# A change to a kernel

A Trainium2 kernel in Tile for eight cores. Each change is traced through the code before it is run; then its result is given, and at the end why.

## The inputs

From the reference program:

~~~python
D_MODEL = 1024
BATCH = 1
SEQ = 256
DEPTH = 2
GRID_W = 64
SSM_WIDTH = D_MODEL
SSM_GROUP = 16
SSM_GROUPS = SSM_WIDTH // SSM_GROUP
SSM_STATE = 64
SSM_DIRS = 2
LOG_STEP_MIN = math.log(1e-3)
LOG_STEP_MAX = math.log(1e-1)
N_HEADS = 16
N_KV_HEADS = 4
HEAD_DIM = D_MODEL // N_HEADS
Q_PER_KV = N_HEADS // N_KV_HEADS
ROPE_AXIS_DIM = HEAD_DIM // 2
ROPE_THETA = 10000.0
ATTN_BLOCK = 128
QKV_WIDTH = (N_HEADS + 2 * N_KV_HEADS) * HEAD_DIM
D_FF = ((8 * D_MODEL // 3 + 127) // 128) * 128
N_EXPERTS = 8
TOP_K = 2
D_FF_EXPERT = 7 * D_MODEL // 2
N_EVEN = (DEPTH + 1) // 2
N_ODD = DEPTH // 2
NORM_EPS = 1e-6
kernel_name = "hybrid_s5_axial_gqa_moe_encoder"
~~~

The reference program's inputs, by name, type and shape, before any split over the cores:

~~~text
x: bfloat16 [1, 256, 1024]
norm_gains: bfloat16 [2, 4, 1024]
ssm_w_in: bfloat16 [1, 1024, 1024]
ssm_lambda_re: bfloat16 [1, 2, 64, 64]
ssm_lambda_im: bfloat16 [1, 2, 64, 64]
ssm_log_step: bfloat16 [1, 2, 64]
ssm_b_re: bfloat16 [1, 2, 64, 64, 16]
ssm_b_im: bfloat16 [1, 2, 64, 64, 16]
ssm_c_re: bfloat16 [1, 2, 64, 16, 64]
ssm_c_im: bfloat16 [1, 2, 64, 16, 64]
ssm_d: bfloat16 [1, 1024]
ssm_w_glu: bfloat16 [1, 1024, 1024]
ssm_w_out: bfloat16 [1, 1024, 1024]
ffn_w_gate: bfloat16 [1, 1024, 2816]
ffn_w_up: bfloat16 [1, 1024, 2816]
ffn_w_down: bfloat16 [1, 2816, 1024]
attn_w_qkv: bfloat16 [1, 1024, 1536]
attn_q_gain: bfloat16 [1, 64]
attn_k_gain: bfloat16 [1, 64]
attn_w_out: bfloat16 [1, 1024, 1024]
moe_w_router: bfloat16 [1, 1024, 8]
moe_w_gate: bfloat16 [1, 8, 1024, 3584]
moe_w_up: bfloat16 [1, 8, 1024, 3584]
moe_w_down: bfloat16 [1, 8, 3584, 1024]
~~~

## The kernel

This version passes the check below. Parts that the changes do not touch are left out, as marked.

~~~python
import math
from contextlib import nullcontext
import numpy as np
import concourse.bass as bass
from concourse import mybir
F32 = mybir.dt.float32
F16 = mybir.dt.float16
BF = mybir.dt.bfloat16
ACT = mybir.ActivationFunctionType
OP = mybir.AluOpType
AX = mybir.AxisListType
ALL = ("core_a", "core_b", "hbm")
GROUPS = [list(range(8))]
EPS = 1e-6
TWO_PI = 6.283184
NS = (96, 104, 112, 120, 128, 136, 144, 152, 160, 176, 192, 224, 256)
def input_shard_spec():
    return {
        "ssm_w_in": (None, None, ALL),
        "ssm_lambda_re": (None, None, ALL, None),
        "ssm_lambda_im": (None, None, ALL, None),
        "ssm_log_step": (None, None, ALL),
        "ssm_b_re": (None, None, ALL, None, None),
        "ssm_b_im": (None, None, ALL, None, None),
        "ssm_c_re": (None, None, ALL, None, None),
        "ssm_c_im": (None, None, ALL, None, None),
        "ssm_d": (None, ALL),
        "ssm_w_glu": (None, None, ALL),
        "ssm_w_out": (None, None, ALL),
        "ffn_w_gate": (None, None, ALL),
        "ffn_w_up": (None, None, ALL),
        "ffn_w_down": (None, None, ALL),
        "attn_w_out": (None, None, ALL),
        "moe_w_gate": (None, ALL, None, None),
        "moe_w_up": (None, ALL, None, None),
        "moe_w_down": (None, ALL, None, None),
    }
def _tables():
    eye = np.eye(128)
    ones = np.ones((128, 128))
    blk = np.kron(np.eye(2), np.ones((64, 64)))
    rot = np.zeros((128, 128))
    for m in range(0, 128, 2):
        rot[m + 1, m] = -1.0
        rot[m, m + 1] = 1.0
    j = np.arange(256)
    t = (j % 32) * 8 + j // 32
    row, col = t // 64, t % 64
    freqs = 10000.0 ** (-np.arange(0, 32, 2, dtype=np.float64) / 32)
    ang = np.concatenate([row[:, None] * freqs, col[:, None] * freqs], axis=1)
    d = (np.arange(128) % 64) // 2
    cosT = np.cos(ang)[:, d].T
    sinT = np.sin(ang)[:, d].T
    mask = np.kron(np.eye(8), np.ones((16, 1)))
    tri = np.triu(np.ones((128, 128)), 1)
    iota = np.tile(np.concatenate([np.arange(256), np.array(NS[:-1]) + 0.5]), (128, 1))
    half = np.concatenate([eye, ones, blk, rot, cosT, sinT, mask, tri, iota], axis=1).astype(np.float16)
    k8 = np.arange(8)
    c32 = np.arange(32)
    fwd_s, bwd_s = 8 - k8, k8 + 1
    fwd_o, bwd_o = k8, 7 - k8
    fa = np.concatenate([fwd_s - 8, fwd_o, [1], 8 * c32])
    ba = np.concatenate([bwd_s - 8, bwd_o, [1], 8 * (31 - c32)])
    fm = np.concatenate([fwd_s, fwd_o, [1]])
    bm = np.concatenate([bwd_s, bwd_o, [1]])
    f = np.concatenate([fa, fm])
    b = np.concatenate([ba, bm])
    expo = np.concatenate([np.tile(f, (64, 1)), np.tile(b, (64, 1))], axis=0)
    full = np.concatenate([eye, expo], axis=1).astype(np.float32)
    return half, full
def kernel(tc, ins, outs):
    nc = tc.nc
    out = outs[0]
    V, S, T, G = nc.vector, nc.scalar, nc.tensor, nc.gpsimd
# ... lines 75 to 77 left out
    pid = nc.sync.partition_id()
    ctx = []
    def pool(name, bufs=1, side="left"):
        cm = tc.sbuf_pool(name=name, bufs=bufs, side=side)
        ctx.append(cm)
        return cm.__enter__()
    base = pool("base")
    cur = [base]
    def tl(shape, dtype, name, p=None, tag=None):
        return (p or cur[0]).tile(shape, dtype, name=name, tag=tag or name)
    def open_pool(name):
        cm = tc.sbuf_pool(name=name, bufs=1, side="right", reuse_waits="tile")
        cur[0] = cm.__enter__()
        return cm
    hs = pool("hs", 2)
    agp = pool("agp", 2)
    ep1 = pool("e1", 3)
    ep1_cm = ctx[-1]
    wp_cm = tc.sbuf_pool(name="weights", bufs=1, side="right")
    wp = wp_cm.__enter__()
    ph1 = open_pool("ph1")
    wm_cm = tc.psum_pool(name="psW", bufs=1)
    wmp = wm_cm.__enter__()
    ps_cm = tc.psum_pool(name="psA", bufs=7)
    psp = ps_cm.__enter__()
    cnt = [0]
    def ps(shape, dtype=F32):
        cnt[0] += 1
        return psp.tile(shape, dtype, name=f"ps{cnt[0]}", tag="bank")
# ... lines 107 to 118 left out
    ident = half[:, 0:128]
    ones = half[:, 128:256]
# ... lines 121 to 125 left out
    tri = half[:, 1032:1160]
    iota = half[:, 1160:1416]
    lims = half[:, 1416:1416 + len(NS) - 1]
# ... lines 129 to 138 left out
    for i, nm in enumerate(("ssm_b_re", "ssm_b_im")):
        for d in range(2):
            nc.sync.dma_start(out=bt[64 * d:64 * d + 64, i], in_=ins[nm][0, d].rearrange("g p s -> p g s"))
    for i, nm in enumerate(("ssm_c_re", "ssm_c_im")):
        nc.sync.dma_start(out=ct[:, i], in_=ins[nm][0].rearrange("d g s p -> (g s) d p"))
    dsk = tl([128, 1], BF, "dsk")
    G.dma_start(out=dsk[:], in_=ins["ssm_d"][0].rearrange("(p o) -> p o", o=1))
# ... lines 146 to 157 left out
    wqkv = tl([128, 8, 320], BF, "wqkv", wp)
    wq_d = ins["attn_w_qkv"][0].rearrange("(k p) n -> p k n", p=128)
    nc.sync.dma_start(out=wqkv[:, :, 0:128], in_=wq_d[:, :, bass.ds(pid * 128, 128)])
    kvh = pid // 2
    for dst in (128, 192):
        nc.sync.dma_start(out=wqkv[:, :, dst:dst + 64], in_=wq_d[:, :, bass.ds(kvh * 64 + 1024, 64)])
    nc.sync.dma_start(out=wqkv[:, :, 256:320], in_=wq_d[:, :, bass.ds(kvh * 64 + 1280, 64)])
    qkg = tl([128, 2], BF, "qkg", wp)
    for i, nm in enumerate(("attn_q_gain", "attn_k_gain")):
        for d in range(2):
            G.dma_start(out=qkg[64 * d:64 * d + 64, i:i + 1], in_=ins[nm][0].rearrange("(p o) -> p o", o=1))
    w_ao = tl([128, 8, 128], BF, "w_ao", wp)
    nc.sync.dma_start(out=w_ao[:], in_=ins["attn_w_out"][0].rearrange("(k p) n -> p k n", p=128))
    w_rt = tl([128, 8, 8], BF, "w_rt", base)
    nc.sync.dma_start(out=w_rt[:], in_=ins["moe_w_router"][0].rearrange("(k p) n -> p k n", p=128))
    experts = []
    def alloc_chunk(c, p):
        wg = p.tile([128, 2, 8, 512], BF, name=f"wg{c}", tag="wg")
        wd = p.tile([128, 4, 1024], BF, name=f"wd{c}", tag="wd")
        experts.append((wg, wd))
    def load_piece(n, after=None):
        c, j = n // 3, n % 3
        wg, wd = experts[c]
        cs = slice(512 * c, 512 * c + 512)
        if j < 2:
            dst = wg[:, j]
            src = ins[("moe_w_gate", "moe_w_up")[j]][0, 0, :, cs]
            first = wg[0:1, j, 0, 0:1]
        else:
            dst = wd[:]
            src = ins["moe_w_down"][0, 0, cs]
            first = wd[0:1, 0, 0:1]
        if after is not None and lead[0] is None:
            V.tensor_copy(first, after)
        with tc.issue_after(lead[0].ins) if lead[0] is not None else nullcontext():
            d = nc.sync.dma_start(out=dst, in_=src.rearrange("(k p) n -> p k n", p=128))
        if after is not None:
            lead[0] = d
    def load_pieces(lo, hi, after):
        lead[0] = None
        for n in range(lo, hi):
            load_piece(n, after)
    lead = [None]
    for c in range(3):
        alloc_chunk(c, ep1)
    for n in range(3):
        load_piece(n)
    S.preload_act_table_set("natural_log_exp_and_others")
    eps = tl([128, 1], F32, "eps", base)
    V.memset(eps[:], EPS)
    identb = tl([128, 128], BF, "identb", base)
    V.tensor_copy(identb[:], ident)
    onesb = tl([128, 128], BF, "onesb", base)
    V.memset(onesb[:], 1.0)
    def gain(l, i):
        o = (l * 4 + i) * 8
        return gT[:, o:o + 8]
    pidv = nc.vector.partition_id()
    def table(name, *after):
        if not after:
            S.preload_act_table_set(name)
            return
        with tc.issue_after(after[-1].ins):
            S.preload_act_table_set(name)
    def rsqrt_mean(dst, src, n, bias=None):
        S.activation(dst, src, ACT.Ln, bias=eps[:] if bias is None else bias, scale=1.0 / n)
        return S.activation(dst, dst, ACT.Exp, scale=-0.5)
    wbank = wmp.tile([128, 512], F32, name="wbank", tag="w")
    def warm(n, after):
        with tc.issue_after(after.ins):
            for _ in range(n):
                T.matmul(wbank[:], lhsT=ident, rhs=half[:, 0:512], start=True, stop=True)
    def spread(r, name, dtype=F16, tag="spread"):
        d = tl([128, 2, 128], dtype, "d" + name, tag=tag + ("b" if dtype == BF else ""))
        for t in range(2):
            V.tensor_scalar(d[:, t], ident, r[:, t:t + 1], None, OP.mult)
        return d
    def bcast(r, name, permute=False):
        d = spread(r, name)
        p = ps([128, 256])
        T.matmul(p[:], lhsT=ones, rhs=d[:].rearrange("p t c -> p (t c)"), start=True, stop=True)
        o = tl([128, 256], F16, "o" + name)
        if permute:
            S.copy(o[:].rearrange("p (t c) -> p t c", t=8), p[:].rearrange("p (c t) -> p t c", t=8))
        else:
            S.copy(o[:], p[:])
        return o
    def allgather(mine, name, width=256):
        every = agp.tile([128, 8, width], F16, name=name, tag="ag")
        with tc.collective(replica_groups=GROUPS, shared_outs=[every[:]], sems=1) as cc:
            (recv,) = cc.sems
            inc = cc.remote_dma_broadcast_einops(every[:], mine, remote_sem=recv, repeat="R p f -> S p R f")
            cc.wait_inc(recv, inc, acquire=[every[:]])
        return every
    NST = 4
    def prepare_send(hT, name):
        hown = tl([128, 256], F16, "hown" + name, tag="hown")
        V.tensor_copy(hown[:].unsqueeze(1), hT[:, bass.ds(pidv, 1), :])
        sq = tl([128, NST, 256], BF, "sq" + name, tag="sqs")
        V.tensor_tensor(sq[:, 3], hown[:], hown[:], OP.mult)
        return hown, sq
    def send(pm, l, i, prep, name):
        hown, sq = prep
        g = gown[:, l * 4 + i:l * 4 + i + 1]
        pay = tl([128, 256], F16, "pay" + name, tag="pay")
        V.tensor_scalar(pay[:], pm, g, None, OP.mult)
        S.activation(sq[:, 0], pm, ACT.Square)
        V.tensor_tensor(sq[:, 1], pay[:], hown[:], OP.mult)
        V.tensor_tensor(sq[:, 2], pay[:], pay[:], OP.mult)
        pst_ = ps([128, NST, 2])
        for j in (3, 1, 2, 0):
            for t in range(2):
                st_i = T.matmul(pst_[:, j, t:t + 1], lhsT=sq[:, j, 128 * t:128 * t + 128], rhs=onesb[:, 0:1], start=True, stop=True)
        warm(7, st_i)
        stv = pst_[:].rearrange("p a b -> p (a b)")
        pb = tl([128, 4 * NST], F16, "pstat" + name, tag="pstat")
        hl = pb[:].bitcast(BF)
        V.tensor_copy(hl[:, 0:2 * NST], stv)
        V.tensor_tensor(hl[:, 2 * NST:], stv, hl[:, 0:2 * NST], OP.subtract)
        every = agp.tile([128, 8, 256], F16, name="ag" + name, tag="ag")
        stats = tl([128, 8, 4 * NST], F16, "sg" + name, base)
        with tc.collective(replica_groups=GROUPS, shared_outs=[every[:], stats[:]], sems=2) as cc:
            s0, s1 = cc.sems
            i0 = cc.remote_dma_broadcast_einops(every[:], pay[:], remote_sem=s0, repeat="R p f -> S p R f")
            i1 = cc.remote_dma_broadcast_einops(stats[:], pb[:], remote_sem=s1, repeat="R p f -> S p R f")
            cc.wait_inc(s0, i0, acquire=[every[:]])
            cc.wait_inc(s1, i1, acquire=[stats[:]])
        return every, stats
    def receive(evs, hT, name):
        ev, stats = evs
        st = tl([128, NST, 2], F32, "st" + name, tag="st_")
        V.tensor_reduce(st[:].rearrange("p a b -> p (a b)"), stats[:].bitcast(BF).rearrange("p r (h q) -> p q r h", h=2), AX.XY, OP.add)
        r1 = tl([128, 2], F32, "r1" + name, tag="r1_")
        rsqrt_mean(r1[:], st[:, 0], 1024)
        rB = bcast(r1, "rB" + name)
        hn = hs.tile([128, 8, 256], F16, name="h" + name, tag="h")
        tmp = tl([128, 8, 256], F16, "tmp" + name, tag="tmp")
        for eng, a, b in ((V, 0, 2), (G, 6, 8), (V, 2, 4), (V, 4, 6)):
            eng.tensor_tensor(tmp[:, a:b], ev[:, a:b, 0:256], rB[:].unsqueeze(1).to_broadcast([128, b - a, 256]), OP.mult)
            eng.tensor_tensor(hn[:, a:b], tmp[:, a:b], hT[:, a:b], OP.add)
        a_ = tl([128, 2], F32, "a" + name, tag="a_")
        V.tensor_tensor(a_[:], st[:, 2], r1[:], OP.mult)
        V.scalar_tensor_tensor(a_[:], st[:, 1], 2.0, a_[:], OP.mult, OP.add)
        V.tensor_tensor(a_[:], a_[:], r1[:], OP.mult)
        ms = tl([128, 2], F32, "ms" + name, tag="ms_")
        V.tensor_tensor(ms[:], a_[:], st[:, 3], OP.add)
        r2 = tl([128, 2], F32, "r2" + name, base)
        r2_i = rsqrt_mean(r2[:], ms[:], 1024)
        return hn, ms, r2, r2_i
    ssx = tl([128, 2], F32, "ssx")
    junk = tl([128, 1024], BF, "junk")
    xT = hs.tile([128, 8, 256], F16, name="xT", tag="h")
# ... lines 310 to 332 left out
    LR, LI, LRS, W = (prm[:, i, :] for i in range(4))
# ... lines 334 to 339 left out
    MAGIC = 12582912.0
# ... lines 341 to 343 left out
    table("trig_and_small", mag_i)
    def turns(dst, lo, n, name):
        a = tl([128, 2, 8, n], F32, "an" + name)
        V.tensor_tensor(a[:, 0], wr[:].unsqueeze(2).to_broadcast([128, 8, n]),
                        expA[:, lo:lo + n].unsqueeze(1).to_broadcast([128, 8, n]), OP.mult)
        V.tensor_scalar(a[:, 1], a[:, 0], 0.25, None, OP.add)
        r = tl([128, 2, 8, n], F32, "rn" + name)
        V.tensor_scalar(r[:], a[:], MAGIC, MAGIC, OP.add, OP.subtract)
        V.tensor_tensor(a[:], a[:], r[:], OP.subtract)
        return S.activation(dst, a[:], ACT.Sin, scale=TWO_PI)
# ... lines 354 to 359 left out
    pwx = tl([128, 2, 2, 8, 8, 16], F16, "pwx")
    def expand(m):
        for i in (1, 0):
            r = S.copy(pwx[:, m, i], pw[:, i, :, 8 * m:8 * m + 8].unsqueeze(3).to_broadcast([128, 8, 8, 16]))
        return r
# ... lines 365 to 422 left out
    V.transpose(ut[:].rearrange("p a t s -> p t a s"), u16[:].rearrange("p (t a s) -> p t a s", t=8, a=2))
    def mul(e, m, i, src, j, name):
        t = tl([128, 8, 8, 16], F16, name)
        for g in (0, 4):
            e.tensor_tensor(t[:, g:g + 4], pwx[:, m, i, g:g + 4], src[:, j, g:g + 4].unsqueeze(2).to_broadcast([128, 4, 8, 16]), OP.mult)
        return t
# ... lines 429 to 442 left out
        for hf in range(2):
# ... lines 444 to 511 left out
    py = ps([128, 256])
# ... lines 513 to 524 left out
        T.matmul(o, lhsT=pcs[:, 0, g, :], rhs=ore[:, g], start=True, stop=False, tile_position=pos)
        T.matmul(o, lhsT=psn[:, 1, g, :], rhs=ore[:, g], start=False, stop=False, tile_position=pos)
        T.matmul(o, lhsT=psn[:, 0, g, :], rhs=noim[:, g], start=False, stop=False, tile_position=pos)
# ... lines 528 to 544 left out
    wrf = w_rt[:].bitcast(F16)
# ... lines 546 to 552 left out
    th = tl([128, 256], F16, "th")
    th_i = S.activation(th[:], pg[:], ACT.Tanh, scale=0.5)
    g2 = tl([128, 256], F16, "g2")
    V.scalar_tensor_tensor(g2[:], th[:], 1.0, gh[:], OP.add, OP.mult)
    table("natural_log_exp_and_others", th_i)
    gB = allgather(g2[:], "agB")
    pm = ps([128, 256])
# ... lines 560 to 562 left out
    ph1.__exit__(None, None, None)
    ph2 = open_pool("ph2")
    h1, _, r1, r1_i = receive(mx, xT, "1")
    load_pieces(3, 5, h1[0:1, 0, 0:1])
    table("silu_and_others", r1_i)
    actE = tl([128, 3, 8, 256], F16, "actE")
    afs = []
    for m in range(3):
        mw = 128 if m < 2 else 96
        pg2 = ps([128, 2, 256])
        for j in range(2):
            for k in range(8):
                T.matmul(pg2[0:mw, j], lhsT=wguf[:, k, j, 128 * m:128 * m + mw], rhs=h1[:, k, :], start=k == 0, stop=k == 7)
        if m == 0:
            r1 = bcast(r1, "rF")
            with tc.issue_after(r1_i.ins):
                for k in range(8):
                    S.activation(wqf[:, k], wqkv[:, k], ACT.Copy, scale=gain(1, 0)[:, k:k + 1])
                V.tensor_tensor(wrf, w_rt[:], gain(1, 2).unsqueeze(2).to_broadcast([128, 8, 8]), OP.mult)
            prep2 = prepare_send(h1, "2")
        gu = tl([128, 2, 256], F32, f"gu{m % 2}")
        V.tensor_tensor(gu[0:mw], pg2[0:mw], r1[0:mw].unsqueeze(1).to_broadcast([mw, 2, 256]), OP.mult)
        sl = tl([128, 256], F16, f"sl{m % 2}")
        sl_i = S.activation(sl[0:mw], gu[0:mw, 0], ACT.Silu)
        af = tl([128, 256], F16, f"af{m}")
        if mw < 128:
            V.memset(af[96:128], 0.0)
        V.tensor_tensor(af[0:mw], sl[0:mw], gu[0:mw, 1], OP.mult)
        afs.append(af)
    with tc.collective(replica_groups=GROUPS, shared_outs=[actE[:, m] for m in range(3)], sems=3) as cc:
        incs = [cc.remote_dma_broadcast_einops(actE[:, m], afs[m][:], remote_sem=cc.sems[m], repeat="R p f -> S p R f") for m in range(3)]
# ... lines 594 to 596 left out
    for m in range(3):
        mw = 128 if m < 2 else 96
        for s in range(8):
            T.matmul(pf[:], lhsT=wdn[0:mw, s, m, :], rhs=actE[0:mw, m, s, :], start=m == 0 and s == 0, stop=m == 2 and s == 7)
    table("natural_log_exp_and_others", sl_i)
    fx = send(pf[:], 0, 3, prep2, "2")
    h2, ms2, r2, _ = receive(fx, h1, "2")
    load_pieces(5, 9, h2[0:1, 0, 0:1])
    prep3 = prepare_send(h2, "3")
    e2 = tl([128, 2], F32, "e2t")
    V.tensor_scalar(e2[:], ms2[:], 64 * EPS / 1024, 64 * EPS * EPS, OP.mult, OP.add)
    de = spread(e2, "de", BF)
    qkgf = tl([128, 2], F32, "qkgf")
# ... lines 610 to 645 left out
    scale = 1.0 / 8.0
# ... lines 647 to 653 left out
        psc = ps([128, 2, 256])
# ... lines 655 to 679 left out
    o16 = tl([128, 256], F16, "o16")
    S.copy(o16[:], po[:])
    oA = allgather(o16[:], "agE")
    pa = ps([128, 256])
    for k in range(8):
        T.matmul(pa[:], lhsT=w_ao[:, k, :], rhs=oA[:, k, :], start=k == 0, stop=k == 7)
    ax = send(pa[:], 1, 1, prep3, "3")
    h3, _, r3, _ = receive(ax, h2, "3")
    ph2.__exit__(None, None, None)
    wp_cm.__exit__(None, None, None)
    ep3 = tc.sbuf_pool(name="e3", bufs=4, side="left", reuse_waits="tile")
    ctx.append(ep3)
    ep3p = ep3.__enter__()
    for c in range(3, 7):
        alloc_chunk(c, ep3p)
    ph3 = open_pool("ph3")
    hnat = agp.tile([128, 2, 1024], F16, name="hnat", tag="ag")
    plg = ps([128, 2, 8])
    for t in range(2):
        for k in range(8):
            T.matmul(plg[:, t], lhsT=h3[:, k, 128 * t:128 * t + 128], rhs=wrf[:, k, :], start=k == 0, stop=k == 7)
    for t in range(2):
        p = ps([128, 1024], F16)
        for k in range(8):
            T.transpose(p[:, 128 * k:128 * k + 128], h3[:, k, 128 * t:128 * t + 128], ident)
        S.copy(hnat[:, t], p[:])
    gow = tl([128, 2], F32, "gownr")
    lg = tl([128, 2, 8], F32, "lg")
    top = tl([128, 2, 8], F32, "top")
    nm = tl([128, 2], F32, "nm")
    ee = tl([128, 2, 8], F32, "ee")
    em = tl([128, 2, 8], F32, "em")
    se = tl([128, 2], F32, "se")
    V.tensor_tensor(lg[:], plg[:], r3[:].unsqueeze(2).to_broadcast([128, 2, 8]), OP.mult)
    for t in range(2):
        V.max(top[:, t], lg[:, t])
    mk = tl([128, 2, 8], F32, "mk")
    V.tensor_tensor(mk[:], lg[:], top[:, :, 1:2].to_broadcast([128, 2, 8]), OP.is_ge)
    mown = tl([128, 2], F16, "mown")
    V.tensor_copy(mown[:].unsqueeze(2), mk[:, :, bass.ds(pidv, 1)])
    prk = ps([128, 3])
    T.matmul(prk[:, 0:1], lhsT=tri, rhs=mown[:, 0:1], start=True, stop=True)
    T.matmul(prk[:, 1:2], lhsT=ones, rhs=mown[:, 0:1], start=True, stop=False)
    T.matmul(prk[:, 1:2], lhsT=tri, rhs=mown[:, 1:2], start=False, stop=True)
    T.matmul(prk[:, 2:3], lhsT=ones, rhs=mown[:, 0:1], start=True, stop=False)
    T.matmul(prk[:, 2:3], lhsT=ones, rhs=mown[:, 1:2], start=False, stop=True)
    rk = tl([128, 3], F32, "rk")
    V.tensor_copy(rk[:], prk[:])
    mr = tl([128, 2], F32, "mr")
    V.tensor_tensor(mr[:], mown[:], r3[:], OP.mult)
    vi = tl([1, len(NS) - 1], F32, "vi")
    vs = tl([1, 1], F32, "vs")
    V.scalar_tensor_tensor(vi[:], lims[0:1], rk[0:1, 2:3], ones[0:1, 0:len(NS) - 1], OP.is_lt, OP.mult, accum_out=vs[:])
    vx = tl([1, 1], mybir.dt.int32, "vx")
    V.tensor_copy(vx[:], vs[:])
    sel = tl([128, 2, 256], F16, "sel")
    for t in range(2):
        V.tensor_scalar(sel[:, t], iota, rk[:, t:t + 1], mr[:, t:t + 1], OP.is_equal, OP.mult)
    hg = tl([128, 8, 256], F16, "hg")
    for kp in range(4):
        pgt = ps([128, 2, 256])
        for i in range(2):
            k = 2 * kp + i
            for t in range(2):
                T.matmul(pgt[:, i], lhsT=hnat[:, t, 128 * k:128 * k + 128], rhs=sel[:, t], start=t == 0, stop=t == 1)
            if kp % 2:
                S.activation(hg[:, k], pgt[:, i], ACT.Copy, scale=gain(1, 2)[:, k:k + 1])
            else:
                V.tensor_scalar(hg[:, k], pgt[:, i], gain(1, 2)[:, k:k + 1], None, OP.mult)
    V.tensor_scalar(nm[:], top[:, :, 0], -1.0, None, OP.mult)
    for t in range(2):
        ee_i = S.activation(ee[:, t], lg[:, t], ACT.Exp, bias=nm[:, t:t + 1])
    V.tensor_tensor(em[:], mk[:], ee[:], OP.mult)
    V.tensor_reduce(se[:], em[:], AX.X, OP.add)
    V.reciprocal(se[:], se[:])
    V.tensor_tensor(gow[:].unsqueeze(2), em[:, :, bass.ds(pidv, 1)], se[:].unsqueeze(2), OP.mult)
    gsel = tl([128, 2, 256], F16, "gsel", tag="sel")
    for t in range(2):
        V.tensor_scalar(gsel[:, t], iota, rk[:, t:t + 1], gow[:, t:t + 1], OP.is_equal, OP.mult)
    gT_ = tl([128, 2, 256], F16, "gTs")
    mo = hs.tile([128, 8, 8, 32], F16, name="mo", tag="h")
    table("silu_and_others", ee_i)
    load_pieces(9, 21, h3[0:1, 0, 0:1])
    engs = [mybir.EngineType.PE, mybir.EngineType.Activation, mybir.EngineType.DVE, mybir.EngineType.SP]
    vreg = {}
    for en, h in zip(engs, (nc.tensor, nc.scalar, nc.vector, nc.sync)):
        vreg[en] = h.value_load(vx[0:1, 0:1], min_val=0, max_val=len(NS) - 1)
    ps_cm.__exit__(None, None, None)
    wm_cm.__exit__(None, None, None)
    acc_cm = tc.psum_pool(name="psAcc", bufs=1)
    accp = acc_cm.__enter__()
    gu_cm = tc.psum_pool(name="psGU", bufs=4)
    gup = gu_cm.__enter__()
    ap_cm = tc.sbuf_pool(name="act", bufs=2, side="right")
    apool = ap_cm.__enter__()
    for arm in tc.Switch(vreg, len(NS)):
        N = NS[arm]
        acc = [accp.tile([128, 2, 256], F32, name=f"acc{i}_{N}", tag=f"acc{i}") for i in range(4)]
        def gate_up(c):
            wg, wd = experts[c]
            at = apool.tile([128, 4, 256], F16, name=f"at{c}_{N}", tag="at")
            for j in range(4):
                pgu = gup.tile([128, 2, 256], F32, name=f"gu{c}_{j}_{N}", tag="gu")
                for i in range(2):
                    for k in range(8):
                        T.matmul(pgu[:, i, 0:N], lhsT=wg[:, i, k, 128 * j:128 * j + 128], rhs=hg[:, k, 0:N], start=k == 0, stop=k == 7)
                st = apool.tile([128, 256], F16, name=f"st{c}_{j}_{N}", tag="st")
                st_i = S.activation(st[:, 0:N], pgu[:, 0, 0:N], ACT.Silu)
                V.tensor_tensor(at[:, j, 0:N], st[:, 0:N], pgu[:, 1, 0:N], OP.mult)
            if c == 6:
                table("natural_log_exp_and_others", st_i)
            if c == 0:
                p = gup.tile([128, 2, 256], F16, name=f"pgs_{N}", tag="gu")
                for st in range(2):
                    for t in range(2):
                        T.transpose(p[:, st, 128 * t:128 * t + 128], gsel[:, t, 128 * st:128 * st + 128], ident)
                V.tensor_copy(gT_[:], p[:])
            return at
        def down(c, at):
            wg, wd = experts[c]
            for dm in range(8):
                for j in range(4):
                    T.matmul(acc[dm // 2][:, dm % 2, 0:N], lhsT=wd[:, j, 128 * dm:128 * dm + 128], rhs=at[:, j, 0:N],
                             start=c == 0 and j == 0 and dm % 2 == 0, stop=c == 6 and j == 3 and dm % 2 == 1, skip_group_check=True)
        with tc.manual_schedule(engines={mybir.EngineType.PE}):
            prev = None
            for c in range(7):
                at = gate_up(c)
                if prev is not None:
                    down(c - 1, prev)
                prev = at
            wd = experts[6][1]
            nst = (N + 127) // 128
            yT = agp.tile([128, 8, 256], F16, name=f"yT_{N}", tag="ag")
            yn = apool.tile([128, 2, 1024], F16, name=f"yn_{N}", tag="yn", bufs=1)
            ws = [128] * nst
            lo = 128 * nst
            if N < lo:
                V.memset(yT[:, :, N:lo], 0.0)
            def fin_down(i):
                for dm in (2 * i, 2 * i + 1):
                    for j in range(4):
                        T.matmul(acc[i][:, dm % 2, 0:N], lhsT=wd[:, j, 128 * dm:128 * dm + 128], rhs=prev[:, j, 0:N],
                                 start=False, stop=j == 3 and dm % 2 == 1, skip_group_check=True)
                (V.tensor_copy if i % 2 else S.copy)(yT[:, 2 * i:2 * i + 2, 0:N], acc[i][:, :, 0:N])
            def fin_turn(i):
                for st, w in enumerate(ws):
                    p = gup.tile([128, 2, 128], F16, name=f"pyn{i}_{st}_{N}", tag="gu")
                    for j in range(2):
                        T.transpose(p[0:w, j], yT[:, 2 * i + j, 128 * st:128 * st + w], ident)
                    (S.copy if (i + st) % 2 else V.tensor_copy)(yn[0:w, st, 256 * i:256 * i + 256], p[0:w].rearrange("p a b -> p (a b)"))
            def fin_scatter(i):
                p = gup.tile([128, 2, 256], F32, name=f"psc{i}_{N}", tag="gu")
                for j in range(2):
                    k = 2 * i + j
                    for st, w in enumerate(ws):
                        T.matmul(p[:, j], lhsT=yn[0:w, st, 128 * k:128 * k + 128], rhs=gT_[0:w, st], start=st == 0, stop=st == nst - 1)
                src = p[:].rearrange("p k (s c) -> p s k c", s=8)
                (V.tensor_copy if i % 2 else S.copy)(mo[:, :, 2 * i:2 * i + 2, :], src)
            fin_down(0)
            fin_down(1)
            fin_turn(0)
            fin_down(2)
            fin_turn(1)
            fin_scatter(0)
            fin_down(3)
            fin_turn(2)
            fin_scatter(1)
            fin_turn(3)
            fin_scatter(2)
            fin_scatter(3)
    gu_cm.__exit__(None, None, None)
    acc_cm.__exit__(None, None, None)
    psp = None
    fin_cm = tc.psum_pool(name="psF", bufs=1)
    finp = fin_cm.__enter__()
    rs = agp.tile([128, 8, 256], F16, name="rs", tag="ag")
    with tc.collective(replica_groups=GROUPS, shared_outs=[rs[:]], sems=1) as cc:
        (recv,) = cc.sems
        inc = cc.remote_dma_broadcast_einops(rs[:], mo[:].rearrange("p s k c -> p s (k c)"), remote_sem=recv, rearrange="R p S f -> S p R f")
        cc.wait_inc(recv, inc, acquire=[rs[:]])
    ap_cm.__exit__(None, None, None)
# ... lines 862 to 865 left out
    pr_ = finp.tile([128, 256], F32, name="prs", tag="prs")
    for r in range(8):
        T.matmul(pr_[:], lhsT=ident, rhs=rs[:, r, :], start=r == 0, stop=r == 7)
    fsq = tl([128, 8, 32], BF, "fsq")
    S.activation(fsq[:].rearrange("p k c -> p (k c)"), pr_[:], ACT.Square)
    pn_ = finp.tile([128, 32], F32, name="pnf", tag="pnf")
    for k in range(8):
        T.matmul(pn_[:], lhsT=onesb[:], rhs=fsq[:, k, :], start=k == 0, stop=k == 7)
    rf = tl([128, 32], F32, "rf")
    rsqrt_mean(rf[:], pn_[:], 1024)
    h3s = tl([128, 8, 32], F16, "h3s")
    V.tensor_copy(h3s[:], h3[:, :, bass.ds(pidv * 32, 32)])
    prg = tl([128, 8, 32], F32, "prg")
    V.tensor_tensor(prg[:], pr_[:].rearrange("p (k c) -> p k c", k=8), gain(1, 3).unsqueeze(2).to_broadcast([128, 8, 32]), OP.mult)
    f1 = tl([128, 8, 32], F32, "f1")
    V.tensor_tensor(f1[:], prg[:], rf[:].unsqueeze(1).to_broadcast([128, 8, 32]), OP.mult)
    f2 = tl([128, 8, 32], F16, "f2")
    V.tensor_tensor(f2[:], f1[:], h3s[:], OP.add)
    po_ = [finp.tile([32, 4, 128], F16, name=f"pof{i}", tag=f"pof{i}") for i in range(2)]
    fo = tl([32, 1024], BF, "fo")
    for i in range(2):
        for k in range(4):
            T.transpose(po_[i][:, k, :], f2[:, 4 * i + k, :], ident)
        (V.tensor_copy if i else S.copy)(fo[:, 512 * i:512 * i + 512], po_[i][:].rearrange("p k n -> p (k n)"))
    fin = tl([32, 8, 1024], BF, "fin")
# ... lines 891 to 901 left out
~~~

## The check

Each version is built for the chip and then run in the instruction-level simulator with its race detector on. The run must end, and the outputs must be finite and agree with the reference within bounds. A version can fail by a data race, a semaphore race, a deadlock, NaN or inf, wrong values, a read of memory that it has not written, or a refusal by the build. The simulator fills memory that was never written with NaN and refuses most reads of bytes that still belong to an earlier tile. Tile gives a tile its slot at its first write; tiles of one tag take their slots in the order in which the code first writes them, while other ready work may be reordered; a deadlock over slots is found when the kernel is built. The race detector takes semaphore waits and drains, with what follows from them, as order. Queue order serves between TensorE's matmuls and transposes, except in the row-tile case below; on another engine it does not order a compute instruction's write after an earlier compute instruction's read, whatever the distance. It also counts as data races, when nothing orders them, two engines on one PSUM bank and 32-partition quadrant, reads included; two matmuls from different row tiles of one tiling mode into one bank and quadrant; and two Pool instructions in which different Q7 cores both read or both write the same 16 partitions, the cores being counted from each operand's start partition. A wait on an engine's compute instruction covers its earlier compute instructions. Most reads of SBUF or PSUM bytes last written under another tensor's name are refused, padding included.

## Change 1, to the kernel above

~~~diff
--- before.py
+++ after.py
@@ -13,7 +13,9 @@
 GROUPS = [list(range(8))]
 EPS = 1e-6
 TWO_PI = 6.283184
-NS = (96, 104, 112, 120, 128, 136, 144, 152, 160, 176, 192, 224, 256)
+NS = (32, 40, 48, 56, 64, 72, 80, 88, 96, 104, 112, 120, 128, 136, 144, 152, 160, 176, 192, 224, 256)
+EG = 2
+E_AX, F_AX = {2: (("core_a", "core_b"), "hbm"), 4: ("core_a", ("core_b", "hbm"))}[EG]
 def input_shard_spec():
     return {
         "ssm_w_in": (None, None, ALL),
@@ -31,9 +33,9 @@
         "ffn_w_up": (None, None, ALL),
         "ffn_w_down": (None, None, ALL),
         "attn_w_out": (None, None, ALL),
-        "moe_w_gate": (None, ALL, None, None),
-        "moe_w_up": (None, ALL, None, None),
-        "moe_w_down": (None, ALL, None, None),
+        "moe_w_gate": (None, E_AX, None, F_AX),
+        "moe_w_up": (None, E_AX, None, F_AX),
+        "moe_w_down": (None, E_AX, F_AX, None),
     }
 def _tables():
     eye = np.eye(128)
@@ -91,7 +93,7 @@
         return cm
     hs = pool("hs", 2)
     agp = pool("agp", 2)
-    ep1 = pool("e1", 3)
+    ep1 = pool("e1", 5)
     ep1_cm = ctx[-1]
     wp_cm = tc.sbuf_pool(name="weights", bufs=1, side="right")
     wp = wp_cm.__enter__()
@@ -168,40 +170,45 @@
             G.dma_start(out=qkg[64 * d:64 * d + 64, i:i + 1], in_=ins[nm][0].rearrange("(p o) -> p o", o=1))
     w_ao = tl([128, 8, 128], BF, "w_ao", wp)
     nc.sync.dma_start(out=w_ao[:], in_=ins["attn_w_out"][0].rearrange("(k p) n -> p k n", p=128))
-    w_rt = tl([128, 8, 8], BF, "w_rt", base)
-    nc.sync.dma_start(out=w_rt[:], in_=ins["moe_w_router"][0].rearrange("(k p) n -> p k n", p=128))
-    experts = []
-    def alloc_chunk(c, p):
-        wg = p.tile([128, 2, 8, 512], BF, name=f"wg{c}", tag="wg")
-        wd = p.tile([128, 4, 1024], BF, name=f"wd{c}", tag="wd")
-        experts.append((wg, wd))
-    def load_piece(n, after=None):
-        c, j = n // 3, n % 3
-        wg, wd = experts[c]
-        cs = slice(512 * c, 512 * c + 512)
+    w_rt = tl([128, 8, 8 + EG], BF, "w_rt", base)
+    wr_d = ins["moe_w_router"][0].rearrange("(k p) n -> p k n", p=128)
+    nc.sync.dma_start(out=w_rt[:, :, 0:8], in_=wr_d)
+    nc.sync.dma_start(out=w_rt[:, :, 8:8 + EG], in_=wr_d[:, :, bass.ds((pid // EG) * EG, EG)])
+    pieces = []
+    def alloc_pieces(n, p):
+        for _ in range(n):
+            c = len(pieces)
+            pieces.append(p.tile([128, 7168], BF, name=f"wx{c}", tag="wx"))
+    def piece(n):
+        if n % 3 < 2:
+            return pieces[n][:].rearrange("p (k f) -> p k f", k=8)
+        return pieces[n][:].rearrange("p (j n) -> p j n", j=7)
+    def load_half(n, after=None):
+        c, hf = n // 2, n % 2
+        u, j = c // 3, c % 3
+        e, part = u * EG // 4, u % (4 // EG)
+        fs = 896 * part
         if j < 2:
-            dst = wg[:, j]
-            src = ins[("moe_w_gate", "moe_w_up")[j]][0, 0, :, cs]
-            first = wg[0:1, j, 0, 0:1]
+            src = ins[("moe_w_gate", "moe_w_up")[j]][0, e, 512 * hf:512 * hf + 512, fs:fs + 896]
+            dst = piece(c)[:, 4 * hf:4 * hf + 4]
         else:
-            dst = wd[:]
-            src = ins["moe_w_down"][0, 0, cs]
-            first = wd[0:1, 0, 0:1]
+            lo, hi = ((0, 4), (4, 7))[hf]
+            src = ins["moe_w_down"][0, e, fs + 128 * lo:fs + 128 * hi]
+            dst = piece(c)[:, lo:hi]
         if after is not None and lead[0] is None:
-            V.tensor_copy(first, after)
+            V.tensor_copy(dst[0:1, 0, 0:1], after)
         with tc.issue_after(lead[0].ins) if lead[0] is not None else nullcontext():
             d = nc.sync.dma_start(out=dst, in_=src.rearrange("(k p) n -> p k n", p=128))
         if after is not None:
             lead[0] = d
-    def load_pieces(lo, hi, after):
+    def load_halves(lo, hi, after):
         lead[0] = None
         for n in range(lo, hi):
-            load_piece(n, after)
+            load_half(n, after)
     lead = [None]
-    for c in range(3):
-        alloc_chunk(c, ep1)
+    alloc_pieces(5, ep1)
     for n in range(3):
-        load_piece(n)
+        load_half(n)
     S.preload_act_table_set("natural_log_exp_and_others")
     eps = tl([128, 1], F32, "eps", base)
     V.memset(eps[:], EPS)
@@ -563,7 +570,7 @@
     ph1.__exit__(None, None, None)
     ph2 = open_pool("ph2")
     h1, _, r1, r1_i = receive(mx, xT, "1")
-    load_pieces(3, 5, h1[0:1, 0, 0:1])
+    load_halves(3, 5, h1[0:1, 0, 0:1])
     table("silu_and_others", r1_i)
     actE = tl([128, 3, 8, 256], F16, "actE")
     afs = []
@@ -578,7 +585,7 @@
             with tc.issue_after(r1_i.ins):
                 for k in range(8):
                     S.activation(wqf[:, k], wqkv[:, k], ACT.Copy, scale=gain(1, 0)[:, k:k + 1])
-                V.tensor_tensor(wrf, w_rt[:], gain(1, 2).unsqueeze(2).to_broadcast([128, 8, 8]), OP.mult)
+                V.tensor_tensor(wrf, w_rt[:], gain(1, 2).unsqueeze(2).to_broadcast([128, 8, 8 + EG]), OP.mult)
             prep2 = prepare_send(h1, "2")
         gu = tl([128, 2, 256], F32, f"gu{m % 2}")
         V.tensor_tensor(gu[0:mw], pg2[0:mw], r1[0:mw].unsqueeze(1).to_broadcast([mw, 2, 256]), OP.mult)
@@ -601,7 +608,7 @@
     table("natural_log_exp_and_others", sl_i)
     fx = send(pf[:], 0, 3, prep2, "2")
     h2, ms2, r2, _ = receive(fx, h1, "2")
-    load_pieces(5, 9, h2[0:1, 0, 0:1])
+    load_halves(5, 10, h2[0:1, 0, 0:1])
     prep3 = prepare_send(h2, "3")
     e2 = tl([128, 2], F32, "e2t")
     V.tensor_scalar(e2[:], ms2[:], 64 * EPS / 1024, 64 * EPS * EPS, OP.mult, OP.add)
@@ -687,14 +694,13 @@
     h3, _, r3, _ = receive(ax, h2, "3")
     ph2.__exit__(None, None, None)
     wp_cm.__exit__(None, None, None)
-    ep3 = tc.sbuf_pool(name="e3", bufs=4, side="left", reuse_waits="tile")
+    ep3 = tc.sbuf_pool(name="e3", bufs=7, side="left", reuse_waits="tile")
     ctx.append(ep3)
     ep3p = ep3.__enter__()
-    for c in range(3, 7):
-        alloc_chunk(c, ep3p)
+    alloc_pieces(7, ep3p)
     ph3 = open_pool("ph3")
     hnat = agp.tile([128, 2, 1024], F16, name="hnat", tag="ag")
-    plg = ps([128, 2, 8])
+    plg = ps([128, 2, 8 + EG])
     for t in range(2):
         for k in range(8):
             T.matmul(plg[:, t], lhsT=h3[:, k, 128 * t:128 * t + 128], rhs=wrf[:, k, :], start=k == 0, stop=k == 7)
@@ -703,67 +709,61 @@
         for k in range(8):
             T.transpose(p[:, 128 * k:128 * k + 128], h3[:, k, 128 * t:128 * t + 128], ident)
         S.copy(hnat[:, t], p[:])
-    gow = tl([128, 2], F32, "gownr")
-    lg = tl([128, 2, 8], F32, "lg")
+    lg = tl([128, 2, 8 + EG], F32, "lg")
     top = tl([128, 2, 8], F32, "top")
-    nm = tl([128, 2], F32, "nm")
-    ee = tl([128, 2, 8], F32, "ee")
-    em = tl([128, 2, 8], F32, "em")
+    V.tensor_tensor(lg[:], plg[:], r3[:].unsqueeze(2).to_broadcast([128, 2, 8 + EG]), OP.mult)
+    for t in range(2):
+        V.max(top[:, t], lg[:, t, 0:8])
+    mown = tl([128, 2, EG], F16, "mown")
+    V.tensor_tensor(mown[:], lg[:, :, 8:], top[:, :, 1:2].to_broadcast([128, 2, EG]), OP.is_ge)
+    prk = ps([128, 3, EG])
+    T.matmul(prk[:, 0], lhsT=tri, rhs=mown[:, 0], start=True, stop=True)
+    T.matmul(prk[:, 1], lhsT=ones, rhs=mown[:, 0], start=True, stop=False)
+    T.matmul(prk[:, 1], lhsT=tri, rhs=mown[:, 1], start=False, stop=True)
+    T.matmul(prk[:, 2], lhsT=ones, rhs=mown[:, 0], start=True, stop=False)
+    T.matmul(prk[:, 2], lhsT=ones, rhs=mown[:, 1], start=False, stop=True)
+    rk = tl([128, 3, EG], F32, "rk")
+    V.tensor_copy(rk[:], prk[:])
+    mr = tl([128, 2, EG], F32, "mr")
+    V.tensor_tensor(mr[:], mown[:], r3[:].unsqueeze(2).to_broadcast([128, 2, EG]), OP.mult)
+    vi = tl([1, len(NS) - 1], F32, "vi")
+    vs = tl([1, EG], F32, "vs")
+    vx = tl([1, EG], mybir.dt.int32, "vx")
+    for i in range(EG):
+        V.scalar_tensor_tensor(vi[:], lims[0:1], rk[0:1, 2, i:i + 1], ones[0:1, 0:len(NS) - 1], OP.is_lt, OP.mult, accum_out=vs[:, i:i + 1])
+    V.tensor_copy(vx[:], vs[:])
+    sel = [tl([128, 2, 256], F16, f"sel{i}") for i in range(EG)]
+    gsel = [tl([128, 2, 256], F16, f"gsel{i}") for i in range(EG)]
+    gT_ = [tl([128, 2, 256], F16, f"gTs{i}") for i in range(EG)]
+    for t in range(2):
+        V.tensor_scalar(sel[0][:, t], iota, rk[:, t, 0:1], mr[:, t, 0:1], OP.is_equal, OP.mult)
+    dl = tl([128, 2, EG + 1], F32, "dl")
+    V.tensor_tensor(dl[:, :, 0:EG], lg[:, :, 8:], top[:, :, 0:1].to_broadcast([128, 2, EG]), OP.subtract)
+    V.tensor_tensor(dl[:, :, EG:], top[:, :, 1:2], top[:, :, 0:1], OP.subtract)
+    ee = tl([128, 2, EG + 1], F32, "ee")
+    ee_i = S.activation(ee[:], dl[:], ACT.Exp)
+    table("silu_and_others", ee_i)
     se = tl([128, 2], F32, "se")
-    V.tensor_tensor(lg[:], plg[:], r3[:].unsqueeze(2).to_broadcast([128, 2, 8]), OP.mult)
-    for t in range(2):
-        V.max(top[:, t], lg[:, t])
-    mk = tl([128, 2, 8], F32, "mk")
-    V.tensor_tensor(mk[:], lg[:], top[:, :, 1:2].to_broadcast([128, 2, 8]), OP.is_ge)
-    mown = tl([128, 2], F16, "mown")
-    V.tensor_copy(mown[:].unsqueeze(2), mk[:, :, bass.ds(pidv, 1)])
-    prk = ps([128, 3])
-    T.matmul(prk[:, 0:1], lhsT=tri, rhs=mown[:, 0:1], start=True, stop=True)
-    T.matmul(prk[:, 1:2], lhsT=ones, rhs=mown[:, 0:1], start=True, stop=False)
-    T.matmul(prk[:, 1:2], lhsT=tri, rhs=mown[:, 1:2], start=False, stop=True)
-    T.matmul(prk[:, 2:3], lhsT=ones, rhs=mown[:, 0:1], start=True, stop=False)
-    T.matmul(prk[:, 2:3], lhsT=ones, rhs=mown[:, 1:2], start=False, stop=True)
-    rk = tl([128, 3], F32, "rk")
-    V.tensor_copy(rk[:], prk[:])
-    mr = tl([128, 2], F32, "mr")
-    V.tensor_tensor(mr[:], mown[:], r3[:], OP.mult)
-    vi = tl([1, len(NS) - 1], F32, "vi")
-    vs = tl([1, 1], F32, "vs")
-    V.scalar_tensor_tensor(vi[:], lims[0:1], rk[0:1, 2:3], ones[0:1, 0:len(NS) - 1], OP.is_lt, OP.mult, accum_out=vs[:])
-    vx = tl([1, 1], mybir.dt.int32, "vx")
-    V.tensor_copy(vx[:], vs[:])
-    sel = tl([128, 2, 256], F16, "sel")
-    for t in range(2):
-        V.tensor_scalar(sel[:, t], iota, rk[:, t:t + 1], mr[:, t:t + 1], OP.is_equal, OP.mult)
-    hg = tl([128, 8, 256], F16, "hg")
-    for kp in range(4):
-        pgt = ps([128, 2, 256])
-        for i in range(2):
-            k = 2 * kp + i
-            for t in range(2):
-                T.matmul(pgt[:, i], lhsT=hnat[:, t, 128 * k:128 * k + 128], rhs=sel[:, t], start=t == 0, stop=t == 1)
-            if kp % 2:
-                S.activation(hg[:, k], pgt[:, i], ACT.Copy, scale=gain(1, 2)[:, k:k + 1])
-            else:
-                V.tensor_scalar(hg[:, k], pgt[:, i], gain(1, 2)[:, k:k + 1], None, OP.mult)
-    V.tensor_scalar(nm[:], top[:, :, 0], -1.0, None, OP.mult)
-    for t in range(2):
-        ee_i = S.activation(ee[:, t], lg[:, t], ACT.Exp, bias=nm[:, t:t + 1])
-    V.tensor_tensor(em[:], mk[:], ee[:], OP.mult)
-    V.tensor_reduce(se[:], em[:], AX.X, OP.add)
+    V.tensor_scalar(se[:].unsqueeze(2), ee[:, :, EG:], 1.0, None, OP.add)
     V.reciprocal(se[:], se[:])
-    V.tensor_tensor(gow[:].unsqueeze(2), em[:, :, bass.ds(pidv, 1)], se[:].unsqueeze(2), OP.mult)
-    gsel = tl([128, 2, 256], F16, "gsel", tag="sel")
-    for t in range(2):
-        V.tensor_scalar(gsel[:, t], iota, rk[:, t:t + 1], gow[:, t:t + 1], OP.is_equal, OP.mult)
-    gT_ = tl([128, 2, 256], F16, "gTs")
+    gow = tl([128, 2, EG], F32, "gow")
+    V.tensor_tensor(gow[:], ee[:, :, 0:EG], mown[:], OP.mult)
+    V.tensor_tensor(gow[:], gow[:], se[:].unsqueeze(2).to_broadcast([128, 2, EG]), OP.mult)
+    for i in range(1, EG):
+        for t in range(2):
+            G.tensor_scalar(sel[i][:, t], iota, rk[:, t, i:i + 1], mr[:, t, i:i + 1], OP.is_equal, OP.mult)
+    for i in range(EG):
+        for t in range(2):
+            G.tensor_scalar(gsel[i][:, t], iota, rk[:, t, i:i + 1], gow[:, t, i:i + 1], OP.is_equal, OP.mult)
+    h3s = tl([128, 8, 32], F16, "h3s")
+    V.tensor_copy(h3s[:], h3[:, :, bass.ds(pidv * 32, 32)])
     mo = hs.tile([128, 8, 8, 32], F16, name="mo", tag="h")
-    table("silu_and_others", ee_i)
-    load_pieces(9, 21, h3[0:1, 0, 0:1])
+    load_halves(10, 24, h3[0:1, 0, 0:1])
     engs = [mybir.EngineType.PE, mybir.EngineType.Activation, mybir.EngineType.DVE, mybir.EngineType.SP]
-    vreg = {}
-    for en, h in zip(engs, (nc.tensor, nc.scalar, nc.vector, nc.sync)):
-        vreg[en] = h.value_load(vx[0:1, 0:1], min_val=0, max_val=len(NS) - 1)
+    vreg = []
+    for i in range(EG):
+        vreg.append({en: h.value_load(vx[0:1, i:i + 1], min_val=0, max_val=len(NS) - 1)
+                     for en, h in zip(engs, (nc.tensor, nc.scalar, nc.vector, nc.sync))})
     ps_cm.__exit__(None, None, None)
     wm_cm.__exit__(None, None, None)
     acc_cm = tc.psum_pool(name="psAcc", bufs=1)
@@ -772,82 +772,128 @@
     gup = gu_cm.__enter__()
     ap_cm = tc.sbuf_pool(name="act", bufs=2, side="right")
     apool = ap_cm.__enter__()
-    for arm in tc.Switch(vreg, len(NS)):
+    yTs = []
+    for i in range(EG - 1):
+        yTs.append(agp.tile([128, 8, 256], F16, name=f"yT{i}", tag="ag"))
+        G.memset(yTs[i][:], 0.0)
+    yn = hs.tile([128, 2, 1024], F16, name="yn", tag="h")
+    hgs = [apool.tile([128, 8, 256], F16, name="hg", tag="hg", bufs=1)] * EG
+    def run_expert(e, arm):
         N = NS[arm]
-        acc = [accp.tile([128, 2, 256], F32, name=f"acc{i}_{N}", tag=f"acc{i}") for i in range(4)]
-        def gate_up(c):
-            wg, wd = experts[c]
-            at = apool.tile([128, 4, 256], F16, name=f"at{c}_{N}", tag="at")
-            for j in range(4):
-                pgu = gup.tile([128, 2, 256], F32, name=f"gu{c}_{j}_{N}", tag="gu")
+        lab = f"{e}_{N}"
+        last = e == EG - 1
+        hg = hgs[e]
+        acc = [accp.tile([128, 2, 256], F32, name=f"acc{i}_{lab}", tag=f"acc{i}") for i in range(4)]
+        blocks = [(u, js) for u in range(4) if u * EG // 4 == e for js in (range(0, 4), range(4, 7))]
+        def gather():
+            for kp in range(4):
+                pgt = gup.tile([128, 2, 256], F32, name=f"gt{kp}_{lab}", tag="gu")
+                for i in range(2):
+                    k = 2 * kp + i
+                    for t in range(2):
+                        T.matmul(pgt[:, i, 0:N], lhsT=hnat[:, t, 128 * k:128 * k + 128], rhs=sel[e][:, t, 0:N], start=t == 0, stop=t == 1)
+                    if kp % 2:
+                        S.activation(hg[:, k, 0:N], pgt[:, i, 0:N], ACT.Copy, scale=gain(1, 2)[:, k:k + 1])
+                    else:
+                        V.tensor_scalar(hg[:, k, 0:N], pgt[:, i, 0:N], gain(1, 2)[:, k:k + 1], None, OP.mult)
+        def gate_up(b):
+            u, js = blocks[b]
+            at = apool.tile([128, 4, 256], F16, name=f"at{b}_{lab}", tag="at")
+            for x, j in enumerate(js):
+                pgu = gup.tile([128, 2, 256], F32, name=f"gu{b}_{j}_{lab}", tag="gu")
                 for i in range(2):
                     for k in range(8):
-                        T.matmul(pgu[:, i, 0:N], lhsT=wg[:, i, k, 128 * j:128 * j + 128], rhs=hg[:, k, 0:N], start=k == 0, stop=k == 7)
-                st = apool.tile([128, 256], F16, name=f"st{c}_{j}_{N}", tag="st")
+                        T.matmul(pgu[:, i, 0:N], lhsT=piece(3 * u + i)[:, k, 128 * j:128 * j + 128], rhs=hg[:, k, 0:N], start=k == 0, stop=k == 7)
+                st = apool.tile([128, 256], F16, name=f"st{b}_{j}_{lab}", tag="st")
                 st_i = S.activation(st[:, 0:N], pgu[:, 0, 0:N], ACT.Silu)
-                V.tensor_tensor(at[:, j, 0:N], st[:, 0:N], pgu[:, 1, 0:N], OP.mult)
-            if c == 6:
+                V.tensor_tensor(at[:, x, 0:N], st[:, 0:N], pgu[:, 1, 0:N], OP.mult)
+            if last and b == len(blocks) - 1:
                 table("natural_log_exp_and_others", st_i)
-            if c == 0:
-                p = gup.tile([128, 2, 256], F16, name=f"pgs_{N}", tag="gu")
-                for st in range(2):
-                    for t in range(2):
-                        T.transpose(p[:, st, 128 * t:128 * t + 128], gsel[:, t, 128 * st:128 * st + 128], ident)
-                V.tensor_copy(gT_[:], p[:])
             return at
-        def down(c, at):
-            wg, wd = experts[c]
-            for dm in range(8):
-                for j in range(4):
-                    T.matmul(acc[dm // 2][:, dm % 2, 0:N], lhsT=wd[:, j, 128 * dm:128 * dm + 128], rhs=at[:, j, 0:N],
-                             start=c == 0 and j == 0 and dm % 2 == 0, stop=c == 6 and j == 3 and dm % 2 == 1, skip_group_check=True)
+        def gates(i):
+            p = gup.tile([128, 2, 256], F16, name=f"pgs{i}_{lab}", tag="gu")
+            for st in range(2):
+                for t in range(2):
+                    T.transpose(p[:, st, 128 * t:128 * t + 128], gsel[i][:, t, 128 * st:128 * st + 128], ident)
+            V.tensor_copy(gT_[i][:], p[:])
+        def down_pair(b, at, i, final):
+            u, js = blocks[b]
+            for dm in (2 * i, 2 * i + 1):
+                for x, j in enumerate(js):
+                    T.matmul(acc[i][:, dm % 2, 0:N], lhsT=piece(3 * u + 2)[:, j, 128 * dm:128 * dm + 128], rhs=at[:, x, 0:N],
+                             start=b == 0 and x == 0 and dm % 2 == 0, stop=final and x == len(js) - 1 and dm % 2 == 1, skip_group_check=True)
+        def turn(x, i, yT, yn, n):
+            for st in range(n):
+                p = gup.tile([128, 2, 128], F16, name=f"pyn{x}_{i}_{st}_{lab}", tag="gu")
+                for j in range(2):
+                    T.transpose(p[:, j], yT[:, 2 * i + j, 128 * st:128 * st + 128], ident)
+                (S.copy if (i + st) % 2 else V.tensor_copy)(yn[:, st, 256 * i:256 * i + 256], p[:].rearrange("p a b -> p (a b)"))
+        def scatter(x, i, yn, n):
+            p = gup.tile([128, 2, 256], F32, name=f"psc{x}_{i}_{lab}", tag="gu")
+            mp = mo[:, :, 2 * i:2 * i + 2, :]
+            for j in range(2):
+                k = 2 * i + j
+                pre = x > 0 and i % 2 == 0
+                if pre:
+                    T.matmul(p[:, j].rearrange("p (s c) -> p s c", s=8), lhsT=ident, rhs=mo[:, :, k, :], start=True, stop=False)
+                for st in range(n):
+                    T.matmul(p[:, j], lhsT=yn[:, st, 128 * k:128 * k + 128], rhs=gT_[x][:, st], start=st == 0 and not pre, stop=st == n - 1)
+            src = p[:].rearrange("p k (s c) -> p s k c", s=8)
+            if i % 2 == 0:
+                S.copy(mp, src)
+            elif x == 0:
+                V.tensor_copy(mp, src)
+            else:
+                V.tensor_tensor(mp, src, mp, OP.add)
         with tc.manual_schedule(engines={mybir.EngineType.PE}):
+            gather()
+            if e:
+                for i in range(4):
+                    turn(e - 1, i, yTs[e - 1], yn, 2)
             prev = None
-            for c in range(7):
-                at = gate_up(c)
+            for b in range(len(blocks)):
+                at = gate_up(b)
+                if b == 0:
+                    if e:
+                        for i in range(4):
+                            scatter(e - 1, i, yn, 2)
+                    else:
+                        for i in range(EG):
+                            gates(i)
                 if prev is not None:
-                    down(c - 1, prev)
+                    for i in range(4):
+                        down_pair(b - 1, prev, i, False)
                 prev = at
-            wd = experts[6][1]
-            nst = (N + 127) // 128
-            yT = agp.tile([128, 8, 256], F16, name=f"yT_{N}", tag="ag")
-            yn = apool.tile([128, 2, 1024], F16, name=f"yn_{N}", tag="yn", bufs=1)
-            ws = [128] * nst
-            lo = 128 * nst
-            if N < lo:
-                V.memset(yT[:, :, N:lo], 0.0)
+            b = len(blocks) - 1
+            if last:
+                yT = hg
+                nst = (N + 127) // 128
+                if N < 128 * nst:
+                    V.memset(yT[:, :, N:128 * nst], 0.0)
+            else:
+                yT = yTs[e]
             def fin_down(i):
-                for dm in (2 * i, 2 * i + 1):
-                    for j in range(4):
-                        T.matmul(acc[i][:, dm % 2, 0:N], lhsT=wd[:, j, 128 * dm:128 * dm + 128], rhs=prev[:, j, 0:N],
-                                 start=False, stop=j == 3 and dm % 2 == 1, skip_group_check=True)
+                down_pair(b, prev, i, True)
                 (V.tensor_copy if i % 2 else S.copy)(yT[:, 2 * i:2 * i + 2, 0:N], acc[i][:, :, 0:N])
-            def fin_turn(i):
-                for st, w in enumerate(ws):
-                    p = gup.tile([128, 2, 128], F16, name=f"pyn{i}_{st}_{N}", tag="gu")
-                    for j in range(2):
-                        T.transpose(p[0:w, j], yT[:, 2 * i + j, 128 * st:128 * st + w], ident)
-                    (S.copy if (i + st) % 2 else V.tensor_copy)(yn[0:w, st, 256 * i:256 * i + 256], p[0:w].rearrange("p a b -> p (a b)"))
-            def fin_scatter(i):
-                p = gup.tile([128, 2, 256], F32, name=f"psc{i}_{N}", tag="gu")
-                for j in range(2):
-                    k = 2 * i + j
-                    for st, w in enumerate(ws):
-                        T.matmul(p[:, j], lhsT=yn[0:w, st, 128 * k:128 * k + 128], rhs=gT_[0:w, st], start=st == 0, stop=st == nst - 1)
-                src = p[:].rearrange("p k (s c) -> p s k c", s=8)
-                (V.tensor_copy if i % 2 else S.copy)(mo[:, :, 2 * i:2 * i + 2, :], src)
-            fin_down(0)
-            fin_down(1)
-            fin_turn(0)
-            fin_down(2)
-            fin_turn(1)
-            fin_scatter(0)
-            fin_down(3)
-            fin_turn(2)
-            fin_scatter(1)
-            fin_turn(3)
-            fin_scatter(2)
-            fin_scatter(3)
+            if not last:
+                for i in range(4):
+                    fin_down(i)
+            else:
+                fin_down(0)
+                fin_down(1)
+                turn(e, 0, yT, yn, nst)
+                fin_down(2)
+                turn(e, 1, yT, yn, nst)
+                scatter(e, 0, yn, nst)
+                fin_down(3)
+                turn(e, 2, yT, yn, nst)
+                scatter(e, 1, yn, nst)
+                turn(e, 3, yT, yn, nst)
+                scatter(e, 2, yn, nst)
+                scatter(e, 3, yn, nst)
+    for e in range(EG):
+        for arm in tc.Switch(vreg[e], len(NS)):
+            run_expert(e, arm)
     gu_cm.__exit__(None, None, None)
     acc_cm.__exit__(None, None, None)
     psp = None
@@ -873,8 +919,6 @@
         T.matmul(pn_[:], lhsT=onesb[:], rhs=fsq[:, k, :], start=k == 0, stop=k == 7)
     rf = tl([128, 32], F32, "rf")
     rsqrt_mean(rf[:], pn_[:], 1024)
-    h3s = tl([128, 8, 32], F16, "h3s")
-    V.tensor_copy(h3s[:], h3[:, :, bass.ds(pidv * 32, 32)])
     prg = tl([128, 8, 32], F32, "prg")
     V.tensor_tensor(prg[:], pr_[:].rearrange("p (k c) -> p k c", k=8), gain(1, 3).unsqueeze(2).to_broadcast([128, 8, 32]), OP.mult)
     f1 = tl([128, 8, 32], F32, "f1")
~~~

### Trace

1. Inventory, in diff order.
   - `NS` grows from 13 to 21 entries, widening the constant `half` by 8 columns. `EG = 2` is new, and the expert weights are split by expert pair and by half of F.
   - `e1` goes from 3 to 5 buffers, and `w_rt` from 8 to 10 columns, filled by a second DMA.
   - Weights become 12 `wx` pieces, loaded as 24 halves.
   - `wrf`, `plg` and `lg` become 10 wide. `e3` has 7 buffers.
   - Routing is rewritten per expert, with some `G.tensor_scalar`. `h3s` moves earlier. There are two register sets.
   - `yTs` joins tag `ag`, `yn` joins tag `h`, and one `hg` sits in `act`.
   - There are two Switches, with gather inside the arms and scatter accumulating into `mo`.
   - The late `h3s` is removed.

2. Sharding. E is over (core_a, core_b), F over hbm. With the order of `ALL`, core pid = 5 is a=1, b=0, hbm=1: expert shard 2, experts 4 and 5. `bass.ds((pid // EG) * EG, EG)` gives 4 and 5, which agrees. F per core is 3584/2 = 1792. `e = u * EG // 4` gives u=0,1 to e=0 and u=2,3 to e=1; `fs` is 0 or 896. Summing `rs` over all eight cores adds both F halves and all experts, so the sums are complete.

3. Loads.
   - n=0: c=0, hf=0, gate rows 0..511, into k 0..3.
   - n=5: c=2, hf=1, down rows 512..895 (384 rows), into j 4..6.
   - n=23: c=11, u=3, hf=1, e=1, fs=896, rows 1408..1791, which ends on 1792.
   - The calls cover 0..2, 3..4, 5..9 and 10..23: each once. Halves 0..9 fill pieces 0..4 (`e1`), 10..23 pieces 5..11 (`e3`).

   The one-element `V.tensor_copy(dst[0:1, 0, 0:1], after)` lands in the same region that its DMA then writes, under the same tile, so Tile orders the pair.

4. Space. Experts before: 3×24576 + 4×24576 = 172032 B. After: 5×14336 + 7×14336 = 172032 B. `act` before: at 4096, st 1024, yn 4096. After: at, st, hg 4096, an equal sum. `w_rt` adds 32 B and `half` 16 B. The allocation of `half` is in left-out lines, and its width there cannot be seen.

5. Does the duplicated router column compare correctly? `mown` tests `lg[:, :, 8:]` against `top[:, :, 1:2]`, which comes from columns 0..7. Column 8+i holds the same `wrf` values, goes through the same eight matmuls and the same multiplication by `r3`. Equality is needed for a token's second choice. On an array that treats columns alike the bits match; only a simulator that sums columns in different orders would drop tokens. No printed line shows this, so a small doubt remains.

6. Ranks. In `prk[:, 1]`, `ones` on t=0 starts and `tri` on t=1 adds. Each group in the bank finishes before the next start clears bits, and TensorE writes land in issue order according to the Trainium skill's PSUM page. `rk[0:1, 2, i:i + 1]` is the token count. Count 32 gives vs=0 and N=32; 33 > 32.5 gives 1 and N=40; above 224.5 gives 20 and N=256. All halves up to 224.5 are exact in fp16. The register bound 20 fits 21 arms.

7. Gate values. With two chosen, the softmax is exp(l−top0)/(1+exp(top1−top0)). `dl` columns 0..1 and 2 are both written before `ee`. `gow` multiplies by `mown` and the reciprocal. Shapes [128,2,2] agree. `ee_i` precedes the silu table through the edge in `table`. The expert-1 `sel` and both `gsel` are made on Pool from SBUF operands only, so the PSUM ban is not touched; all start at partition 0, so the Q7 cores match between instructions. Both pointer scalars are F32. The Trainium skill does not list this op for Pool, yet nothing forbids it.

8. Tag `h`, two slots. xT slot 0, h1 slot 1, h2 slot 0, h3 slot 1. In the second Switch `turn` writes `yn` before `scatter` writes `mo`, so `yn` takes h2's slot and `mo` h3's. Does a later h3 reader block `mo`? The printed readers are the router matmuls, the transposes, the moved `h3s` copy and the load lead, all ahead of the Switch. The old `V.tensor_copy(h3s[:], h3...)` after it is deleted, which removes the cycle that would otherwise have appeared.

9. Tag `ag`, two slots. ag3 and hnat, then `yTs[0]` in ag3's slot, then `rs` in hnat's. hnat is last read in the e=1 gather, well before `rs`. No arm now takes an `ag` slot, so no third live tile exists.

10. The shared `hg`. In e=0, gather writes 0:N0 and gate_up reads 0:N0. In e=1 gather rewrites 0:N1 after the former reads, which Tile orders. `yT = hg` at the end: `fin_down` copies wait for the acc matmuls, which follow all gate_up matmuls on the PE. With N=40, `V.memset(yT[:, :, N:128 * nst], 0.0)` covers 40..127, so `turn` reads no stale or unwritten byte. With N=136, nst=2 and 136..255 is covered; with 128 or 256 no fill is needed.

11. Is `yTs[0]` complete? `G.memset(yTs[i][:], 0.0)` fills all 256 columns, then `fin_down` overwrites 0:N0. `turn(0, ..., 2)` reads 256 columns, finite everywhere. Pool is not in the Switch engines, but all its work here sits outside the arms.

12. PE loop, e=1. Gather uses four `gu` tiles, turn eight, gate_up(0) four, scatter four, each evacuated by V or S without needing later PE work. Blocks have js of 4,3,4,3. Block 2 needs `at` slot 0; down(0) is issued after gate_up(1) and before gate_up(2), so it is free. Block 3 likewise follows down(1). No slot cycle appears.

13. Accumulation bits in `acc[i]`. The start is at b=0, x=0, dm even only; it clears the whole bank, so the odd half finds clear bits and overwrites. Later blocks add. The final stop is x=2, dm odd. In gather, the evacuation of `pgt[:, 0, 0:N]` and the matmul into `pgt[:, 1]` share a bank; Tile serializes two engines in one bank within a tensor.

14. Scatter twice. x=0 copies all four pairs into `mo`. For x=1, i=0 and 2 begin with `ident` times `mo[:, :, k, :]`, 8×32 columns, matching `(s c)`, and `st == 0 and not pre` keeps the sum. For i=1 and 3, VectorE adds one PSUM input and one SBUF input, which the Trainium skill's PSUM page allows. The `yn` rewrite by the second `turn` waits for the first scatter's reads. With nst=1 the second half is skipped, and `gT_` rows beyond the count are zero anyway.

15. `gT_` is written for both experts in the first Switch by `gates(i)`, before any scatter. The natural-log table is loaded only after the last expert's last silu, so both experts run silu under the right set.

16. Weighing. No certain fault was found. The remaining doubts are the bitwise match of duplicated router columns (wrong values if it fails), the Pool op's acceptance and the unseen `half` width. The riskiest new access is `mo` in h3's slot, closed by the moved `h3s` copy. The forecast is a pass.

Verdict before the run: it passes the check (chance of passing: 77 in 100).

### Result

The version passed the check.

## Why change 1 passed

A near version deadlocked:

~~~text
concourse.bass_interp.DeadlockException: Deadlock detected!
Tile yT_1_32_11159 (needed by I-11160, InstMemset from kernel.py::872) is waiting for a slot of tag 'ag' of pool 'agp' (bufs=2); all of that tag's slots are held by hnat_1115, yT0_1303.
If the tiles on a line above must be live at the same time, raise bufs= for their tag or give some of them another tag.
Core 0, ins I-11176, InstMatmult from kernel.py::829 deadlocked waiting for instruction I-11160, InstMemset from kernel.py::872 to complete in instruction I-11176
Core 0, ins I-11176, InstMatmult from kernel.py::829 deadlocked waiting for instruction I-11167, InstTensorCopy from kernel.py::877 to complete in instruction I-11176
[cut]
~~~

From that version to this one:

~~~diff
--- before.py
+++ after.py
@@ -867,5 +867,5 @@
             b = len(blocks) - 1
             if last:
-                yT = agp.tile([128, 8, 256], F16, name=f"yT_{lab}", tag="ag")
+                yT = hg
                 nst = (N + 127) // 128
                 if N < 128 * nst:
~~~

The easiest place to break is the `ag` tag, with `agp = pool("agp", 2)` giving two slots. In the second Switch two tiles of that tag are live together. `hnat` is read by that arm's `gather()`. `yTs[0]`, written by `G.memset(yTs[i][:], 0.0)` before the first Switch, is read by `turn(e - 1, i, yTs[e - 1], yn, 2)` in the same arm. All 21 arms contain both reads, and a tile's release depends on all its accessors, so neither slot comes free inside the first arm, N=32, although that arm's own reads stand before its write of `yT`.

The passing version gives the last expert no third `ag` tile: `yT = hg` reuses the `act` tile. That is legal because the gate and up matmuls, the last readers of `hg`, stand before the `fin_down` copies in the arm, and the memset fills columns N up to `128 * nst`.

The near version wrote `yT = agp.tile(..., tag="ag")` there. Its message says that `yT_1_32_11159`, first written by an `InstMemset` (N=32, so the fill runs), waits for a slot while `hnat_1115` and `yT0_1303` hold both. An `InstMatmult`, likely a transpose in `turn`, waits on that memset and on a copy into `yT`. The rule comes from the message: tiles live at the same time need as many slots.

On a chip. No chip run of this version is shown, and a pass in the simulator leaves that open.

The trace in hindsight. The forecast was right. Steps 9 and 10 decided it: "No arm now takes an `ag` slot", and `yT = hg` is written only after its readers.

Step 2: "expert shard 2, experts 4 and 5" recounts for pid 5: with two axes of two, a=1 and b=0 is shard 2 of 0..3, so that stands. Step 12: "Gather uses four `gu` tiles, turn eight" recounts as 4 and 4×2=8. Step 4: `sel`, `gsel` and `gTs` move from two slots of 1024 B (`gsel` shared the tag of `sel`) to six, 2048 to 6144 B, and `hg` frees 4096. 

Step 5 rested on a guess about summation order, step 4 partly on the unseen width of `half`.

To carry over. When a kernel's single Switch becomes several that hand tiles on, count for each tag the tiles that the arms of the later Switch read, and compare that with `bufs` before giving an arm another tile of the tag.
